# A change to a kernel

A Trainium2 kernel in raw Bass. Each change is traced through the code before it is run; then its result is given, and at the end why.

## The inputs

From the reference program:

~~~python
D_MODEL = 1024
BATCH = 1
SEQ = 512
DEPTH = 2
GRID_W = 64
CTX_LEN = 256
MIX_WIDTH = D_MODEL
F_GROUPS = 4
F_CH = MIX_WIDTH // 2 // F_GROUPS
F_WIDTH = F_GROUPS * F_CH
H_DIFF = 4
DH = MIX_WIDTH // 2 // H_DIFF // 2
DV = 2 * DH
QK_WIDTH = H_DIFF * 2 * DH
ATT_WIDTH = H_DIFF * DV
F0 = 0
Q0 = F0 + F_WIDTH
K0 = Q0 + QK_WIDTH
V0 = K0 + QK_WIDTH
G0 = V0 + ATT_WIDTH
EVEN_IN = G0 + MIX_WIDTH
CONV_WIDTH = MIX_WIDTH
CONV_K = 3
ODD_IN = 4 * CONV_WIDTH
N_EVEN = (DEPTH + 1) // 2
N_ODD = DEPTH // 2
ROPE_BASE = 10000.0
Q_BLOCK = 128
EPS = 1e-6
ATTN_SCALE = DH ** -0.5
HEAD_DIM = 64
A_HEADS = 8
A_KV = 2
B_HEADS = 8
B_KV = 2
C_HEADS = 16
D_FF = 2816
WINDOW = 128
NA_KH = 8
NA_KW = 16
ROPE_THETA = 10000.0
EVEN_IN_2 = (A_HEADS + 2 * A_KV + B_HEADS + 2 * B_KV) * HEAD_DIM
EVEN_OUT = (A_HEADS + B_HEADS) * HEAD_DIM
ODD_IN_2 = 3 * C_HEADS * HEAD_DIM
ODD_OUT = C_HEADS * HEAD_DIM
NEG_INF = -1e30
_drawn_inputs = setup_inputs
def setup_inputs(seed=0):
    out = dict(first_inputs(seed))
    for name, value in second_inputs(seed + 1).items():
        if name != "x":
            out[name + "_2"] = value
    return out
def setup_inputs(seed=0):
    import zlib
    import numpy as np
    out = dict(_drawn_inputs(seed))
    spreads = {}
    factors = {'even_q_norm': 8.0,
     'even_k_norm': 8.0,
     'even_lambda_q1': 8.0,
     'even_subln': 6.927,
     'mix_norm_2': 2.692,
     'a_q_norm_2': 8.0,
     'a_k_norm_2': 8.0,
     'b_sink_2': 64.0,
     'c_rel_bias_2': 7.107}
    for name, (base, spread) in spreads.items():
        noise = np.random.default_rng([zlib.crc32(name.encode()), seed]).standard_normal(out[name].shape)
        drawn = base * np.exp(spread * noise) if base else spread * noise
        out[name] = __import__('jax').numpy.asarray(drawn.astype(out[name].dtype))
    for name, factor in factors.items():
        out[name] = (out[name] * factor).astype(out[name].dtype)
    return out
~~~

## The kernel

This version passes the check below. Parts that the changes do not touch are left out, as marked.

~~~python
import math
from contextlib import ExitStack
import concourse.bass as bass
from concourse import mybir
import numpy as np
P = 128
F32 = mybir.dt.float32
F32R = mybir.dt.float32r
ALU = mybir.AluOpType
ACT = mybir.ActivationFunctionType
AX = mybir.AxisListType
D = 1024
# ... lines 13 to 19 left out
NA_KW = 16
# ... lines 21 to 41 left out
assert all(n % RAW == 0 for _, n in SEGMENTS)
# ... lines 43 to 51 left out
CALLS = []
# ... lines 53 to 68 left out
NEAR = ((0, DH), (DH, P), (3 * DH, P), (5 * DH, DH))
NEAR_CHUNKS = (slice(0, 4, 3), slice(0, 2), slice(1, 3), slice(2, 4))
NEAR_VALUES = [[(0, 0, 2), (3, 0, 1), (1, 1, 2)], [(2, 2, 4), (1, 2, 3), (3, 3, 4)]]
def blocks(ap, first, step):
    block = ap[:, first:first + P]
# ... lines 74 to 84 left out
def build(nc, wstream, vecs, lams, xt, ctxt, cmat, rope, dft, wmask, nmask, nbias, out):
    with ExitStack() as ctx:
# ... lines 87 to 104 left out
        pb = ctx.enter_context(nc.psum_tensor("pb", [P, 8, 512], F32))
        ident, ones, bones, by_pairs, by_partners = (mat[:, i, :] for i in range(5))
        sq = [nb[:, 0, :], nb[:, 1, :]]
        acc, sd, rstd = nb[:, 2, :], nb[:, 3, :], nb[:, 4, :]
        HALF = TOK // 2
        def area(off, a, b):
            return ar[:, off:off + a * b].rearrange("p (a b) -> p a b", a=a)
        def flat(ap):
            return ap.rearrange("p a b -> p (a b)")
        def vcol(name, i=0):
            return vec[:, VEC[name] + i:VEC[name] + i + 1]
        HA = [area(0, KT, KEYS), area(KT * KEYS, KT, KEYS)]
        DFTN = [[area(14336 + 4096 * m + 2048 * s, 4, HALF) for s in range(2)] for m in range(2)]
        FAB = [[area(22528 + 2048 * b + 1024 * s, 4, 256) for s in range(2)] for b in range(2)]
        FU = [[area(26624 + 1024 * b + 512 * s, 1, TOK)[:, 0, :] for s in range(2)] for b in range(2)]
        DFTC = [area(28672 + 256 * s, 1, 256)[:, 0, :] for s in range(2)]
        KA = [area(14336 + 3072 * s, 4, KEYS) for s in range(2)]
        QA = [area(20480 + 2048 * s, 4, TOK) for s in range(2)]
        VA = [area(24576 + 3072 * s, 6, TOK) for s in range(2)]
        PTA = [[area(3072 * b + 1536 * s, 6, 2 * P) for s in range(2)] for b in range(2)]
        YA = [area(6144 + 4096 * s, KT, TOK) for s in range(2)]
        H = [area(4096 * s, KT, TOK) for s in range(2)]
        A_FFN = [area(8192 + JT * TOK * s, JT, TOK) for s in range(2)]
        YO = [area(8192 + 4096 * s, KT, TOK) for s in range(2)]
        E_Q = [[area(8192 + 6144 * g + 2048 * s, 4, TOK) for s in range(2)] for g in range(2)]
        E_K = [[area(8192 + 6144 * g + 4096 + 512 * s, 1, TOK)[:, 0, :] for s in range(2)] for g in range(2)]
        E_VP = [[ar[:, o:o + 8 * P].rearrange("p (s k c) -> p s k c", s=2, k=4)
                 for o in (8192 + 6144 * g + 5120, 20480 + 1024 * g)] for g in range(2)]
        E_PT = [[area(4096 * b + 2048 * s, 4, TOK) for s in range(2)] for b in range(2)]
        Y2 = [area(22528 + 4096 * s, KT, TOK) for s in range(2)]
        O_V = ar[:, 8192:17408].rearrange("p (z k q c) -> p z k q c", z=18, k=4, q=2)
        O_Y = [[ar[:, 8192 + 1024 * hp + TOK * s:8192 + 1024 * hp + TOK * (s + 1)] for hp in range(KT)] for s in range(2)]
        O_QK = [[[area(2048 * b + 1024 * w + 512 * s, 1, TOK)[:, 0, :] for s in range(2)]
                 for w in range(2)] for b in range(2)]
        O_PT = [[area((4096, 25600)[side] + 2048 * s, 4, TOK) for s in range(2)] for side in range(2)]
        O_H = [area(17408 + 4096 * s, KT, TOK) for s in range(2)]
        O_P = [tb[:, :, :].rearrange("p a b -> p (a b)")[:, 3 * P * i:3 * P * (i + 1)] for i in range(10)]
        def bias_buffer(hp):
            if hp % 2:
                return nb[:, 0:2, :].rearrange("p a b -> p (a b)")[:, 0:6 * P]
            return rt[:, 2:4, :].rearrange("p a b -> p (a b)")[:, 2 * P:8 * P]
        def pbuf(u):
            return tb[:, 3 * (u % 2):3 * (u % 2) + 3, :].rearrange("p a b -> p (a b)")
        fold = tiny[:, 56:64]
        ADA_PAIRS = (0, 0, 2, 1, 1, 1, 1, 1, 1, 1, 1, 1, 1, 1, 1, 1, 1)
        V_ORDER = (3, 4, 2, 5, 0, 1)
        SUMS_AT = (9, 13, 17, 20)
        def sum0(u):
            return tiny[:, 32 + u:33 + u]
# ... lines 154 to 159 stand in the diff
        SINK = 3 * P
        def late(v):
            return 2 if v < 14 else 3
        def pair_late(w):
            return [v for v in (w - 3, w - 2) if 0 <= v < 32 and v + late(v) == w]
        def half_side(w):
            return [s for s in (w - 6, w - 5, w - 4)
                    if 0 <= s < 32 and s + 2 + late(s) + (s > 0 and s % 4 == 0) == w]
        V_BANKS = (2, 2)
        PASSES = ((0, 0), (0, 1), (1, 0))
        HI_FIRST = ((0, 0), (1, 0), (0, 1))
        W = (w_hi, w_lo)
        OWN_HOME = {}
        def weights(part, n, t=0):
            if isinstance(t, int) and t == 0 and n in OWN_HOME:
                return ar[:, OWN_HOME[n] + GW * part:OWN_HOME[n] + GW * (part + 1)]
            return W[part][:, n % SPLIT, :]
        OWN_HOME.update({SPL0["odd2_out"] + 2 + i: 17408 + 2 * GW * i for i in range(4)})
        OUT_BANKS = (0, 1, 4, 5, 0, 1, 2, 3)
        OWN_HOME.update({SPL0["even_out"] + 2 + i: 14336 + 2 * GW * i for i in range(5)})
        OWN_HOME.update({SPL0["odd_in"] + 2 + i: 24576 + 2 * GW * i for i in range(2)})
        OWN_HOME.update({SPL0["gate_in"] + 2 + i: 22528 + 2 * GW * i for i in range(2)})
        ROT_BANKS = (4, 7)
        VA_BANKS = (0, 1, 2, 4, 5, 3)
        GAINS = ("q_g", "k_g", "aq_g", "ak_g")
        def gain_of(name, partner=False):
            c = 64 + GAINS.index(name) + (4 if partner else 0)
            return tiny[:, c:c + 1]
        def axial(ap):
            return ap.rearrange("p (h c x) -> p h x c", c=2, x=32)
        def rotated(c):
            return pb[:, ROT_BANKS[calls_before(c, "rope") % 2], :]
        RING0 = COUNT["ada0"] // RAW
        ADA0 = [b.rearrange("p a b -> p (a b)") for b in (raw[:, 0:2, :], raw[:, 2:4, :], tb[:, 4:8, :], rt[:, :, :])]
        s_ada0 = [sem(f"ada0_loaded{p}") for p in range(4)]
        s_raw = [sem(f"raw_loaded{i}") for i in range(RAW)]
        s_apart = sem("first_output_group_loaded")
        APART = rt[:, 0:2, :].rearrange("p a b -> p (a b)")
        def ring_count(g):
            return 16 * (g // RAW + 1 - RING0) - (16 if g % RAW == 0 and g >= RAW0["even_out"] else 0)
        s_hi, s_half = sem("w_hi_split"), sem("w_hi_half_split")
        s_still = sem("still_zero")
        s_split, s_first = sem("w_split"), sem("w_first_half_split")
        s_group = sem("groups_multiplied")
        s_ada = sem("ada_groups_multiplied")
        s_ev = sem("banks_evacuated")
        s_ld = {n: sem("loaded_" + n) for n in ("vec", "mat", "x", "ctx", "rope", "rope2", "dft", "dftc", "x2", "wmask", "lams",
# ... lines 207 to 234 left out
        at = {n: sem("attn_" + n) for n in ("s", "mx", "e", "r", "p0", "p", "t", "hi", "lo", "o", "ob", "osq", "oss",
                                            "oln", "ors", "y", "yhi", "ylo", "dg", "oad", "c")}
        bt = {n: sem("attn2_" + n) for n in ("s", "mx", "e", "sink", "r", "p", "t", "hi", "lo", "o", "yhi", "ylo")}
        ct = {n: sem("attn3_" + n) for n in ("s", "mx", "e", "p", "t", "hi", "lo", "o", "yhi", "y0", "ylo", "qk_hi", "bm", "r")}
# ... lines 239 to 241 left out
        ns = {n: sem(f"norm_{n}") for n in ("sq", "acc", "ss", "ln", "rs", "t", "hi", "lo")}
# ... lines 243 to 255 left out
        def norm0(norm, what):
            def of(k):
                if k == "n6x":
                    return KT if what in ("hi", "lo") else 0
# ... lines 260 to 278 left out
        def _(sp):
# ... lines 280 to 318 left out
        def _(pool):
            pool.memset(still[:, :], 0.0).then_inc(s_still, 1)
            pool.wait_ge(s_still, 1)
            def split(g, n, t=0, guard=True, pairs=False, after=None):
                j = n % RAW
                src, hi, lo = raw[:, j, :], weights(0, n, t), weights(1, n, t)
                if pairs:
                    src = axial(src)
                    hi, lo = (w.rearrange("p (h x c) -> p h x c", x=32, c=2) for w in (hi, lo))
# ... lines 328 to 331 left out
                pool.tensor_scalar(hi, src, 1.0, 1.0, ALU.mult, ALU.mult).then_inc(s_hi, 1)
                pool.wait_ge(s_hi, t * RAW + (n + 1))
                pool.tensor_tensor(lo, src, hi.bitcast(F32), ALU.subtract).then_inc(s_split, 1)
# ... lines 335 to 367 left out
            def sinks(w):
                if w >= 16 + 4:
                    pool.wait_ge(bt["e"], 2 * (w - 4) + 2)
                else:
                    pool.wait_ge(bt["t"], 2 * (w - 4) + 2)
                for side in range(2):
                    h = 4 * side + (w % 16) // 4
                    pool.tensor_tensor(tb[:, P_ROWS[w % 4][side], SINK:SINK + 1], vcol("sink", h), still[:, 1:2],
                                       ALU.add).then_inc(bt["sink"], 1)
            def bias_mask(w):
                hp, j = divmod(w, 4)
                first, step = NEAR[j]
# ... lines 380 to 383 left out
                for side in range(2):
                    pool.tensor_tensor(in_two(O_P[2 * (w % 5) + side][:, 0:2 * P]),
                                       in_two(masks[:, 2 * P * j:2 * P * (j + 1)]),
                                       blocks(bias_buffer(hp), 3 * P * side + first - P * (j - 1), step),
                                       ALU.subtract).then_inc(ct["bm"], 1)
            for seg, groups in SEGMENTS:
# ... lines 390 to 425 left out
                if seg == "even2_out":
                    split(g0, n0)
                    for w in range(32):
# ... lines 429 to 433 left out
                        pool.wait_ge(bt["r"], w + 1)
                        for side in range(2):
                            p = tb[:, P_ROWS[w % 4][side], (0 if w < 16 else SINK - n):(n if w < 16 else SINK)]
                            pool.tensor_scalar(p, p, tiny[:, 40 + 2 * (w % 4) + side:41 + 2 * (w % 4) + side], 1.0,
                                               ALU.mult, ALU.mult).then_inc(bt["p"], 1)
# ... lines 439 to 441 left out
                if seg == "odd2_qk":
# ... lines 443 to 447 left out
                    pool.wait_ge(ns["lo"], norm0("n6", "lo") + KT)
# ... lines 449 to 472 left out
        def _(pe):
# ... lines 474 to 478 left out
            def group(bank, n, rhs, ready=None, t=0, kn=KT, k0=0, first=True, last=True,
                      middle=None):
                arrived(n, t)
                for k in range(kn):
# ... lines 483 to 486 left out
                    for i, (a, b) in enumerate(PASSES):
                        mm = pe.matmul(pb[:, bank, :], weights(a, n, t)[:, k * P:(k + 1) * P], rhs(b, k0 + k),
                                       start=(first and k == 0 and i == 0),
                                       stop=(last and k == kn - 1 and i == 2))
                mm.then_inc(s_group, 1)
            def side_by_side(many, tile_no, n, rhs, norm, halves=False):
# ... lines 493 to 496 left out
                for k in range(KT // 2):
                    h_ready(norm, "hi")(k)
# ... lines 499 to 518 left out
            def sum_squares_late(norm, bank=7):
                pe.wait_ge(ns["acc"], norm0(norm, "acc") + KT - 1)
                pe.matmul(pb[:, bank, :], ones, acc, start=True, stop=False)
                pe.wait_ge(ns["sq"], norm0(norm, "sq") + KT)
                pe.matmul(pb[:, bank, :], ones, sq[(KT - 1) % 2], start=False, stop=True).then_inc(ns["ss"], 1)
            def sum_squares(norm, bank=7, n=TOK):
                pe.wait_ge(ns["acc"], norm0(norm, "acc") + KT)
                pe.matmul(pb[:, bank, 0:n], ones, acc[:, 0:n], start=True, stop=True).then_inc(ns["ss"], 1)
            def h_ready(norm, part="lo"):
# ... lines 528 to 557 left out
            def fold_rows(src, bank):
                for q in range(4):
                    mm = pe.matmul(pb[:, bank, 8 * q:8 * q + 8], src[:, q * P:(q + 1) * P], fold, start=True, stop=True)
# ... lines 561 to 605 left out
            def qk_extra(c):
                _, _, gain, _, roped, n = CALLS[c]
# ... lines 608 to 676 left out
            def scores_a(u):
                h, t = divmod(u, 4)
# ... lines 679 to 681 left out
                for i, (a, b) in enumerate(PASSES):
                    for n0, n1, bank in ((0, TOK, 4), (TOK, KEYS, 5)):
                        for m in range(2):
                            rows = slice(64 * m, 64 * m + 64)
                            mm = pe.matmul(pb[:, bank + 2 * m, 0:n1 - n0], QA[a][rows, h, t * P:(t + 1) * P],
# ... lines 687 to 689 left out
            def turn_a(u):
                pe.wait_ge(at["p"], u + 1)
                for half in range(2):
                    if u == 14 and half == 1:
                        even_out_part(0, 2, 3)
                    if u >= 1:
                        pe.wait_ge(at["lo"], 2 * (u - 1) + half + 1)
# ... lines 697 to 702 left out
            def values_a(p, part):
                h, t0 = p // 2, 2 * (p % 2) * P
                if part == 0:
                    pe.wait_ge(at["lo"], 4 * p + 4)
# ... lines 707 to 714 left out
            def out_sums_a(h):
                pe.wait_ge(at["oad"], h + 1)
                pe.wait_ge(at["lo"], min(8 * h + 15, 32))
# ... lines 718 to 793 left out
            def ffn(name):
# ... lines 795 to 803 left out
                with pe.Fori(0, 2) as t:
                    for m in range(4):
                        bank_free(t0 + 44 + m, t * 4)
                        for c in range(3):
                            pe.wait_ge(ft["alo"], JT * i + min(8 * c + 8, JT))
                            group(m, n0 + 44 + 3 * m + c, lambda b, k: A_FFN[b][:, k, :], None, t * 12,
                                  kn=min(8, JT - 8 * c), k0=8 * c, first=(c == 0), last=(c == 2))
                if FFN_NEXT[name] == "n8":
                    sum_squares_late(FFN_NEXT[name])
            ffn("ffn0")
            def even2_tile(m):
                bank_free(TILE0["even2"] + m)
                def extras():
                    if m == 1:
                        sum_squares("n3", 5)
                    if 1 <= m <= 10:
                        qk_extra(12 + m - 1)
                group(m % 4, SPL0["even2"] + m, lambda b, k: H[b][:, k, :], h_ready("n3") if m == 0 else None,
                      middle=extras)
            for m in range(11):
                even2_tile(m)
            def turn_v(i):
                pe.wait_ge(s_ev, TILE0["even2"] + 11 + i)
                if i == 1:
                    pe.wait_ge(s_vlo, 4)
                for t in range(4):
                    mm = pe.transpose(pb[:, V_BANKS[i], t * P:(t + 1) * P], tb[:, 6 + i, t * P:(t + 1) * P], ident)
                mm.then_inc(s_vt, 1)
            def pair_b(w):
                return w // 16, (w % 16) // 4, w % 4
            def scores_b(w):
                g, i, j = pair_b(w)
                if 2 <= w < 18:
                    pe.wait_ge(bt["e"], 2 * (w - 2) + 2)
                elif w >= 18:
                    pe.wait_ge(bt["mx"], w - 1)
                lo, hi = (0, 4) if g == 0 else (chunks_of(j)[0], chunks_of(j)[-1] + 1)
                for q, (a, b) in enumerate(PASSES):
                    for side in range(2):
                        rows = slice(64 * side, 64 * side + 64)
                        mm = pe.matmul(pb[:, S_BANKS[w % 2][side], 0:(hi - lo) * P],
                                       E_Q[g][a][rows, i, j * P:(j + 1) * P], E_K[g][b][rows, lo * P:hi * P],
                                       start=(q == 0), stop=(q == 2))
                        if q == 2:
                            mm.then_inc(bt["s"], 1)
            def turn_b(w):
                g, i, j = pair_b(w)
                for side in range(2):
# ... lines 852 to 862 stand in the diff
            BANDED = [[(1, 0, 2), (0, 0, 2), (2, 1, 2)], [(2, 2, 4), (3, 2, 4), (1, 2, 3)]]
            def values_b(half, side):
                head = half // 2
                g = head // 4
                pe.wait_ge(bt["lo"], 4 * half + 2 + side + 1)
                if side == 0 and half % 2 == 0 and head >= 1:
                    pe.wait_ge(bt["ylo"], head)
                pieces = (BANDED if g else GLOBAL)[half % 2]
                for c, (k, q0, q1) in enumerate(pieces):
                    for q, (a, b) in enumerate(PASSES):
                        mm = pe.matmul(pb[:, 2, q0 * P:q1 * P], E_VP[g][a][:, side, k, :],
                                       E_PT[side][b][:, k, q0 * P:q1 * P],
                                       start=(side == 0 and c == 0 and q == 0),
                                       stop=(side == 1 and c == len(pieces) - 1 and q == 2))
                if side == 1:
                    mm.then_inc(bt["o"], 1)
            pe.wait_ge(s_ev, TILE0["even2"] + 10)
            pe.wait_ge(s_qlo, 17)
            def out_piece(m, k0, k1):
                arrived(SPL0["even2_out"] + m)
                for k in range(k0, k1):
                    pe.wait_ge(bt["ylo"], k + 1)
                    for i, (a, b) in enumerate(PASSES):
                        mm = pe.matmul(pb[:, m, :], weights(a, SPL0["even2_out"] + m)[:, k * P:(k + 1) * P],
                                       Y2[b][:, k, :], start=(k == 0 and i == 0), stop=(k == KT - 1 and i == 2))
                if k1 == KT:
                    mm.then_inc(s_group, 1)
            for w in range(32 + 5):
                if w == 1:
                    pe.wait_ge(s_qm, 21)
                if w == 2:
                    pe.wait_ge(s_qm, 22)
                if w == 16:
                    pe.wait_ge(s_qlo, 22)
                if w < 32:
                    scores_b(w)
                if w == 0:
                    turn_v(0)
                if w == 1:
                    even2_tile(11)
                if w == 2:
                    turn_v(1)
                for v in pair_late(w):
                    turn_b(v)
                if w == 4:
                    pe.wait_ge(s_vlo, 6)
                for s in half_side(w):
                    values_b(s // 2, s % 2)
                if w == 34:
                    pe.wait_ge(bt["mx"], 31)
# ... lines 913 to 921 left out
            for half in range(2):
# ... lines 923 to 926 left out
                for i in range(4):
                    n = SPL0["odd2_v"] + 4 * half + i
                    arrived(n)
                    for kk in range(2):
                        k = 2 * i + kk
                        if half == 0:
                            pe.wait_ge(ns["lo"], norm0("n6x", "lo") + k + 1)
# ... lines 934 to 946 left out
            def scores_c(w):
                hp, j = divmod(w, 4)
# ... lines 949 to 951 left out
                first, step = NEAR[j]
                qq, kk = O_QK[hp % 2]
                for i, (a, b) in enumerate(PASSES):
                    for side in range(2):
                        rows = slice(64 * side, 64 * side + 64)
                        mm = pe.matmul(in_two(pb[:, C_BANKS[side], 0:2 * P]), qq[a][rows, j * P:(j + 1) * P],
                                       blocks(kk[b][rows, :], first, step), start=(i == 0), stop=(i == 2))
                        if i == 2:
                            mm.then_inc(ct["s"], 1)
            def turn_c(w):
                for side in range(2):
                    n = 2 * w + side
                    pe.wait_ge(ct["p"], n + 1)
                    if n >= 3:
                        pe.wait_ge(ct["lo"], n - 2)
# ... lines 967 to 971 left out
            def values_c(half, side):
                hp, which = divmod(half, 2)
                pe.wait_ge(ct["lo"], 4 * half + 2 + side + 1)
# ... lines 975 to 984 left out
            def qk_piece(n):
                m, piece = divmod(n, 4)
                if piece == 0:
                    pe.wait_ge(s_ev, TILE0["odd2_qk"] + (m - 1 if m > 1 else -4))
                    arrived(SPL0["odd2_qk"] + m)
                    if m == 0:
                        pe.wait_ge(ns["lo"], norm0("n6", "lo") + KT)
# ... lines 992 to 1037 left out
        def _(act):
# ... lines 1039 to 1045 left out
            def norm_rstd(norm, bank=7, n=TOK, dst=rstd):
# ... lines 1047 to 1049 left out
                act.activation(sd[:, 0:n], pb[:, bank, 0:n], ACT.Ln, scale=1.0 / D, bias=eps_col)\
                    .then_inc(ns["ln"], 1)
                act.wait_ge(ns["ln"], norm0(norm, "ln") + 1)
                act.activation(dst[:, 0:n], sd[:, 0:n], ACT.Exp, scale=-0.5).then_inc(ns["rs"], 1)
            def norm_hi(norm, k, dst, t_in, shift=None):
                act.wait_ge(ns["t"], norm0(norm, "t") + k + 1)
                if shift is None:
                    act.activation(dst, t_in, ACT.Copy).then_inc(ns["hi"], 1)
                else:
                    act.activation(dst, t_in, ACT.Identity, bias=shift).then_inc(ns["hi"], 1)
# ... lines 1060 to 1081 left out
            for k in range(KT):
                scale, shift = par[:, 16 + k:17 + k], par[:, 32 + k:33 + k]
                if k % 2:
                    if k >= 2:
                        act.wait_ge(ns["lo"], k - 1)
                    act.activation(pb[:, 3, :], x[:, k, :], ACT.Identity, scale=scale, bias=shift).then_inc(s_odd, 1)
                act.activation(HA[0][:, k, 0:TOK], x[:, k, :], ACT.Identity, scale=scale, bias=shift)\
                    .then_inc(ns["hi"], 1)
# ... lines 1090 to 1100 left out
            act.wait_ge(ns["lo"], norm0("n0c", "lo") + 8)
# ... lines 1102 to 1127 left out
            def qk_square(c, bank):
                n = CALLS[c][5]
                act.activation(sq[n != TOK][:, 0:n], pb[:, bank, 0:n], ACT.Square).then_inc(s_qsq, 1)
            def qk_rotate(c, bank):
                out = rotated(c)
                for i in range(4):
                    to, of = 32 * i, 32 * (i ^ 1)
                    ins = act.activation(out[to:to + 32, :], pb[of:of + 32, bank, :], ACT.Copy,
# ... lines 1136 to 1148 left out
            def qk_hi_part(c, dst):
                act.wait_ge(s_qm, c + 1)
                act.activation(dst, tb[:, 4, 0:CALLS[c][5]], ACT.Copy).then_inc(s_qhi, 1)
# ... lines 1152 to 1180 left out
            def turned_hi(v, half):
                act.wait_ge(at["t"], 2 * v + half + 1)
                act.activation(PTA[v // 2 % 2][0][:, 3 * half:3 * half + 3, (v % 2) * P:(v % 2) * P + P],
                               pb[:, 2 + half, 0:3 * P].rearrange("p (a b) -> p a b", a=3),
                               ACT.Copy).then_inc(at["hi"], 1)
# ... lines 1186 to 1231 left out
            def next_norm(norm, m, evacuated):
                act.wait_ge(s_ev, evacuated)
                if norm == "n6":
                    gain = vcol("mix_g", 8 + m)
                    act.activation(inner(H[0][:, m, :]), inner_columns(x[:, m, :]), ACT.Copy, scale=gain)
                    act.activation(edges(H[0][:, m, :]), edge_columns(x[:, m, :]), ACT.Copy, scale=gain)\
                        .then_inc(ns["hi"], 1)
                if norm in LATER:
# ... lines 1240 to 1242 left out
                    act.activation(tile(H[0], m), xtile(m), ACT.Copy, scale=scale).then_inc(ns["hi"], 1)
            def tail(norm, tile0):
# ... lines 1245 to 1247 left out
                if norm == "n1":
                    norm_rstd(norm, 3, dst=pb[:, 4, :])
                elif norm != "n3":
                    norm_rstd(norm)
            def hi_tiles(norm, shift=None, permute=False):
                for k in range(KT):
                    act.wait_ge(ns["t"], norm0(norm, "t") + k + 1)
                    dst, src = H[0][:, k, :], pb[:, 5 + k % 2, :] if norm == "n1" else tb[:, k % 2, :]
                    if permute:
                        dst, src = col_order(O_H[0][:, k, :]), by_column(src)
                    if permute and k == 6:
                        v_rows_hi(0)
                    if shift is None:
                        act.activation(dst, src, ACT.Copy).then_inc(ns["hi"], 1)
                    else:
                        act.activation(dst, src, ACT.Identity, bias=par[:, shift + k:shift + k + 1])\
                            .then_inc(ns["hi"], 1)
# ... lines 1265 to 1277 left out
                        act.wait_ge(s_ev, t * 4 + (t0 + 2 * j + 1))
                        act.activation(tb[:, 2 + j, :], tb[:, j, :], ACT.Silu).then_inc(ft["s"], 1)
                        act.wait_ge(ft["a"], t * 2 + (JT * i + j + 1))
                        act.activation(tile(A_FFN[0], t * 2 + j), tb[:, 6 + j, :], ACT.Copy)\
                            .then_inc(ft["ahi"], 1)
                act.preload_act_table_set(LN_EXP)
                tail(nxt, t0 + 44)
            ffn("ffn0")
            dest = {0: E_Q[0][0][:, 0, :], 1: E_Q[0][0][:, 1, :], 2: E_Q[0][0][:, 2, :], 3: E_Q[0][0][:, 3, :],
                    4: E_K[0][0], 5: E_K[1][0], 6: E_Q[1][0][:, 0, :], 7: E_Q[1][0][:, 1, :],
                    8: E_Q[1][0][:, 2, :], 9: E_Q[1][0][:, 3, :]}
            c = 12
            for m in range(10):
                act.wait_ge(s_group, SPL0["even2"] + m + 1)
                if CALLS[c][2] is not None:
                    qk_square(c, m % 4)
                qk_rotate(c, m % 4)
                if m > 0:
                    qk_hi_part(c - 1, dest[m - 1])
                if CALLS[c][2] is not None:
                    qk_root(c)
                if m == 0:
                    act.wait_ge(s_eps, 1)
                    act.wait_ge(s_qrs, 2 * calls_before(c, "norm") + 2)
                    norm_rstd("n3", 5, dst=acc)
                c += 1
            qk_hi_part(21, dest[9])
            wm = nb[:, 1, 0:3 * P]
            act.dma_start(wm, wmask).then_inc(s_ld["wmask"], 16)
            def v_hi(i):
                act.wait_ge(s_vt, i + 1)
                act.wait_ge(s_zero, 2 * (i + 1))
                for side in range(2):
                    cols = slice(64 * side, 64 * side + 64)
                    act.activation(E_VP[i][0][:, side, :, cols],
                                   pb[:, V_BANKS[i], :].rearrange("p (k c) -> p k c", k=4)[:, :, cols], ACT.Copy)\
                        .then_inc(s_vhi, 1)
            for w in range(32 + 6):
                for s in half_side(w - 1):
                    if s % 4 == 3:
                        head = s // 4
                        act.wait_ge(bt["o"], 2 * head + 2)
                        act.activation(Y2[0][:, head, :], pb[:, 2, :], ACT.Copy).then_inc(bt["yhi"], 1)
                for v in pair_late(w):
                    j = v % 4
                    c0, cs = (0, 4) if v < 16 else (chunks_of(j)[0], len(chunks_of(j)))
                    if v % 2 == 0 and v >= 4:
                        act.wait_ge(bt["o"], v // 2 - 1)
                    for side in range(2):
# ... lines 1327 to 1333 stand in the diff
                    n = TOK if g == 0 else P * len(chunks_of(j))
                    act.wait_ge(bt["mx"], w + 1)
                    if w == 3:
                        act.wait_ge(s_vt, 2)
                    if g == 1:
                        act.wait_ge(bt["sink"], 2 * (w - 16) + 2)
                    elif w >= 4:
                        act.wait_ge(bt["t"], 2 * (w - 4) + 2)
                    for side in range(2):
                        p, col = tb[:, P_ROWS[w % 4][side], (0 if g == 0 else SINK - n):(n if g == 0 else SINK + 1)], \
                            2 * (w % 4) + side
                        act.activation(p, pb[:, S_BANKS[w % 2][side], 0:n] if g == 0 else p, ACT.Exp,
                                       bias=tiny[:, 8 + col:9 + col], accum_out=tiny[:, 16 + col:17 + col])\
                            .then_inc(bt["e"], 1)
                if w in (0, 2):
                    v_hi(w // 2)
            tail("n4", TILE0["even2_out"])
            act.dma_start(rt[:, 0:3, :].rearrange("p a b -> p (a b)")[:, 0:8 * P], nmask)\
                .then_inc(s_ld["nmask"], 16)
            ffn("ffn1")
            ffn("ffn2")
            def v_rows_hi(half):
                act.wait_ge(s_group, SPL0["odd2_v"] + 4 * half + 4)
                for t in range(4):
                    act.activation(O_V[:, 8 * half + 2:8 * half + 10, t, 0, :],
                                   pb[:, 4 * half + t, :].rearrange("p (z c) -> p z c", z=8), ACT.Copy,
                                   scale=rcol[:, t:t + 1]).then_inc(s_vhi, 1)
            act.wait_ge(s_csum, 1)
            act.activation(tiny[:, 48:52], pb[:, 6, 0:4], ACT.Ln, scale=1.0 / D, bias=eps_col).then_inc(s_rcol, 1)
            act.wait_ge(s_rcol, 1)
            act.activation(rcol, tiny[:, 48:52], ACT.Exp, scale=-0.5).then_inc(s_rcol, 1)
            act.wait_ge(s_rcol, 2)
            hi_tiles("n6", permute=True)
            v_rows_hi(1)
            def load_bias(hp):
                act.dma_start(bias_buffer(hp).rearrange("p (h c) -> p h c", h=2),
                              nbias[2 * hp:2 * hp + 2].rearrange("h p c -> p h c")).then_inc(s_nb[hp % 2], 16)
            def qk_hi(m):
                i, w = divmod(m, 2)
                if i >= 2:
                    act.wait_ge(ct["s"], 8 * (i - 1))
                act.wait_ge(s_group, SPL0["odd2_qk"] + m + 1)
                act.activation(O_QK[i % 2][w][0], pb[:, m % 2, :], ACT.Copy, scale=-SCALE if w == 0 else 1.0)\
                    .then_inc(ct["qk_hi"], 1)
            load_bias(0)
            load_bias(1)
            qk_hi(0)
            qk_hi(1)
            for w in range(32 + 5):
                if w % 2 == 1 and (w + 3) // 2 < 16:
                    qk_hi((w + 3) // 2)
                if w >= 6 and w % 2 == 0:
                    half = (w - 6) // 2
                    hp, which = divmod(half, 2)
# ... lines 1388 to 1398 left out
                if 2 <= w < 34:
# ... lines 1400 to 1403 left out
                    for side in range(2):
                        n = 2 * v + side
                        act.wait_ge(ct["t"], n + 1)
                        act.activation(O_PT[side][0][:, NEAR_CHUNKS[j], j * P:(j + 1) * P],
                                       in_two(pb[:, CT_BANKS[n % 3], 0:2 * P]),
                                       ACT.Copy).then_inc(ct["hi"], 1)
                if w < 32:
                    hp, j = divmod(w, 4)
# ... lines 1412 to 1425 left out
        def _(dve):
# ... lines 1427 to 1468 left out
            def norm_now(norm, k, src, rs, scale, t_buf):
                if k >= 2:
                    dve.wait_ge(ns["lo"], norm0(norm, "lo") + k - 1)
                dve.scalar_tensor_tensor(t_buf, src, scale, rs, ALU.mult, ALU.mult).then_inc(ns["t"], 1)
            def norm_lo(norm, k, dst_lo, dst_hi, t_buf, shift=None):
                dve.wait_ge(ns["hi"], norm0(norm, "hi") + k + 1)
                if shift is None:
                    dve.wait_ge(ns["t"], norm0(norm, "t") + k + 1)
                    dve.tensor_tensor(dst_lo, t_buf, dst_hi, ALU.subtract).then_inc(ns["lo"], 1)
                else:
                    dve.wait_ge(ns["t"], norm0(norm, "t") + k + 1)
                    dve.scalar_tensor_tensor(dst_lo, t_buf, shift, dst_hi, ALU.add, ALU.subtract)\
                        .then_inc(ns["lo"], 1)
            dve.wait_ge(s_xr, KT)
            def n0_even(k):
                if k >= 2:
                    dve.wait_ge(ns["lo"], k - 1)
                dve.tensor_scalar(pb[:, 2, :], x[:, k, :], par[:, 16 + k:17 + k], par[:, 32 + k:33 + k],
                                  ALU.mult, ALU.add).then_inc(s_even, 1)
            def n0_lo(k):
                dve.wait_ge(s_odd if k % 2 else s_even, k // 2 + 1)
                dve.wait_ge(ns["hi"], k + 1)
                dve.tensor_tensor(HA[1][:, k, 0:TOK], pb[:, 2 + k % 2, :], HA[0][:, k, 0:TOK].bitcast(F32),
                                  ALU.subtract).then_inc(ns["lo"], 1)
# ... lines 1493 to 1524 left out
            for m in range(6):
# ... lines 1526 to 1531 left out
                if 1 <= m < 5:
                    g = m - 1
                    for half in range(2):
                        dve.wait_ge(s_fab_hi, 2 * g + half + 1)
                        dst = [FAB[g % 2][s][:, 2 * half:2 * half + 2, :].rearrange("p a b -> p (a b)")
                               for s in range(2)]
                        dve.tensor_tensor(dst[1], pb[:, 4 + half, :], dst[0].bitcast(F32), ALU.subtract)\
# ... lines 1539 to 1547 left out
            def qk_gain(c, bank):
                _, _, gain, scale, roped, n = CALLS[c]
# ... lines 1550 to 1553 left out
                if not roped:
                    dve.wait_ge(s_qsq, calls_before(c, "norm") + 1)
                    dve.tensor_scalar(tb[:, 5, 0:n], pb[:, bank, 0:n], scale, None, ALU.mult).then_inc(s_qcx, 1)
# ... lines 1557 to 1560 left out
                dve.scalar_tensor_tensor(tb[:, 1, :], pb[:, bank, :], scale, rt[:, 0 if gain is not None else 2, :],
# ... lines 1562 to 1573 left out
            def qk_done(c, evacuated):
                _, _, gain, scale, roped, n = CALLS[c]
# ... lines 1576 to 1594 left out
            def qk_lo_part(c, hi, lo):
                dve.wait_ge(s_qhi, c + 1)
                dve.tensor_tensor(lo, tb[:, 4, 0:CALLS[c][5]], hi.bitcast(F32), ALU.subtract).then_inc(s_qlo, 1)
# ... lines 1598 to 1613 left out
            def v_part_lo(n):
                t = V_ORDER[n]
                bank = VA_BANKS[t]
                dve.wait_ge(s_vhi, n + 1)
                dve.tensor_tensor(VA[1][:, t, :], pb[:, bank, :], VA[0][:, t, :].bitcast(F32), ALU.subtract)\
                    .then_inc(s_ev if bank < 4 else s_vlo, 1)
# ... lines 1620 to 1629 left out
            def turned_lo(v, half):
                cols = slice((v % 2) * P, (v % 2) * P + P)
                dst = [PTA[v // 2 % 2][part][:, 3 * half:3 * half + 3, cols] for part in range(2)]
                dve.wait_ge(at["hi"], 2 * v + half + 1)
                dve.tensor_tensor(dst[1], pb[:, 2 + half, 0:3 * P].rearrange("p (a b) -> p a b", a=3),
                                  dst[0].bitcast(F32), ALU.subtract).then_inc(at["lo"], 1)
# ... lines 1636 to 1699 left out
            def update(norm, m, bank, scale, permute=False):
                xm, src = xtile(m), pb[:, bank, :]
# ... lines 1702 to 1704 left out
            def tail(norm, seg, groups_per_tile, group0, tile0, scale, permute=False, bank0=0, banks=None):
# ... lines 1706 to 1710 left out
                for m in range(8):
# ... lines 1712 to 1715 left out
                    if norm == "n6":
                        dve.wait_ge(ns["hi"], norm0("n6x", "hi") + m + 1)
                        dve.wait_ge(s_ev, tile0 + m + 1)
                        hi, gain = H[0][:, m, :].bitcast(F32), vcol("mix_g", 8 + m)
                        dve.scalar_tensor_tensor(inner(H[1][:, m, :]), inner_columns(x[:, m, :]), gain, inner(hi),
                                                 ALU.mult, ALU.subtract)
                        for side in range(2):
                            ins = dve.scalar_tensor_tensor(edges(H[1][:, m, :])[:, side], edge_columns(x[:, m, :])[:, side],
                                                           gain, edges(hi)[:, side], ALU.mult, ALU.subtract)
                        ins.then_inc(ns["lo"], 1)
                    if norm in LATER:
                        gain, i = LATER[norm]
                        dve.wait_ge(ns["hi"], norm0(norm, "hi") + m + 1)
                        dve.wait_ge(s_ev, tile0 + m + 1)
                        dve.scalar_tensor_tensor(H[1][:, m, :], x[:, m, :], vcol(gain, i + m),
                                                 H[0][:, m, :].bitcast(F32), ALU.mult, ALU.subtract)\
                            .then_inc(ns["lo"], 1)
# ... lines 1733 to 1742 left out
            def norm_tiles(norm, scale, shift=None, permute=False):
                dve.wait_ge(ns["rs"], norm0(norm, "rs") + 1)
                root, t_buf = (pb[:, 4, :], pb[:, 5:7, :]) if norm == "n1" else (rstd, tb[:, 0:2, :])
                for k in range(KT + 1):
                    if k < KT:
                        norm_now(norm, k, x[:, k, :], root, scale(k), t_buf[:, k % 2, :])
                    if k >= 1:
                        q = k - 1
                        lo, hi, t_in = H[1][:, q, :], H[0][:, q, :].bitcast(F32), t_buf[:, q % 2, :]
                        if permute:
                            lo, hi, t_in = col_order(O_H[1][:, q, :]), col_order(O_H[0][:, q, :].bitcast(F32)), \
# ... lines 1754 to 1756 left out
                        norm_lo(norm, q, lo, hi, t_in, None if shift is None else shift(q))
# ... lines 1758 to 1841 left out
            wm = nb[:, 1, 0:3 * P]
            minus_sink = tiny[:, 48:56].rearrange("p (s i) -> p s i", s=2)
            def reciprocals(v):
                c = 2 * (v % 4)
                dve.wait_ge(bt["e"], 2 * v + 2)
                dve.reciprocal(tiny[:, 40 + c:42 + c], tiny[:, 16 + c:18 + c]).then_inc(bt["r"], 1)
            for w in range(32 + 6):
                if 1 <= w < 17 and w != 2:
                    reciprocals(w - 1)
                if w < 32:
                    g, i, j, c = w // 16, (w % 16) // 4, w % 4, 2 * (w % 4)
                    dve.wait_ge(bt["s"], 2 * w + 2)
                    s0, s1 = S_BANKS[w % 2]
                    if g == 0:
                        dve.tensor_reduce(tiny[:, 8 + c:10 + c], pb[:, s0:s1 + 1, :], AX.X, ALU.max, negate=True)\
                            .then_inc(bt["mx"], 1)
                    else:
                        cs = chunks_of(j)
                        n, first = P * len(cs), (cs[0] - j + 1) * P
                        if w == 16:
                            dve.wait_ge(s_ld["wmask"], 16)
                        dve.wait_ge(bt["t"], 2 * (w - 4) + 2)
                        b = 32 + 2 * (w % 2)
                        for side in range(2):
                            link(dve.tensor_tensor_reduce(tb[:, P_ROWS[w % 4][side], SINK - n:SINK],
                                                          pb[:, S_BANKS[w % 2][side], 0:n], wm[:, first:first + n],
                                                          1.0, -3.0e38, ALU.add, ALU.max,
                                                          tiny[:, b + side:b + side + 1]))
                        dve.scalar_tensor_tensor(tiny[:, 8 + c:10 + c], tiny[:, b:b + 2], -1.0, minus_sink[:, :, i],
                                                 ALU.mult, ALU.min).then_inc(bt["mx"], 1)
                if 17 <= w < 33:
                    reciprocals(w - 1)
                if w == 1:
                    v_lo(0)
                    reciprocals(1)
                    v_copy(1)
                if w == 3:
                    v_lo(1)
                for s in half_side(w - 1):
                    if s % 4 == 3:
                        head = s // 4
                        dve.wait_ge(bt["yhi"], head + 1)
                        dve.tensor_tensor(Y2[1][:, head, :], pb[:, 2, :], Y2[0][:, head, :].bitcast(F32),
                                          ALU.subtract).then_inc(bt["ylo"], 1)
                for v in pair_late(w):
                    j = v % 4
                    c0, cs = (0, 4) if v < 16 else (chunks_of(j)[0], len(chunks_of(j)))
                    for side in range(2):
# ... lines 1890 to 1896 stand in the diff
            ffn("ffn2")
            def v_rows_lo(half):
                for t in range(4):
                    dve.wait_ge(s_vhi, 10 + 4 * half + t + 1)
                    dst = [O_V[:, 8 * half + 2:8 * half + 10, t, s, :] for s in range(2)]
                    dve.scalar_tensor_tensor(dst[1], pb[:, 4 * half + t, :].rearrange("p (z c) -> p z c", z=8),
                                             rcol[:, t:t + 1], dst[0].bitcast(F32), ALU.mult, ALU.subtract)\
                        .then_inc(s_ev, 1)
            norm_tiles("n6", lambda k: vcol("mix_g", 8 + k), permute=True)
            v_rows_lo(1)
            def qk_lo(m):
                i, w = divmod(m, 2)
                dve.wait_ge(ct["qk_hi"], m + 1)
                dve.scalar_tensor_tensor(O_QK[i % 2][w][1], pb[:, m % 2, :], -SCALE if w == 0 else 1.0,
                                         O_QK[i % 2][w][0].bitcast(F32), ALU.mult, ALU.subtract)\
                    .then_inc(s_ev, 1)
            qk_lo(0)
            qk_lo(1)
            for w in range(32 + 5):
                if w % 2 == 1 and (w + 3) // 2 < 16:
                    qk_lo((w + 3) // 2)
                if w >= 6 and w % 2 == 0:
                    half = (w - 6) // 2
                    hp, which = divmod(half, 2)
                    dve.wait_ge(ct["yhi"], 2 * half + 2)
                    cols = slice(2 * P * which, 2 * P * (which + 1))
                    for side in range(2):
                        rows = slice(64 * side, 64 * side + 64)
                        dve.tensor_tensor(nb[rows, 2, 0:2 * P], pb[0:64, 7, 2 * P * side:2 * P * (side + 1)],
                                          O_Y[0][hp][rows, cols].bitcast(F32), ALU.subtract).then_inc(ct["y0"], 1)
                    for side in range(2):
                        rows = slice(64 * side, 64 * side + 64)
                        dve.wait_ge(ct["y0"], 2 * half + side + 1)
                        dve.tensor_tensor(O_Y[1][hp][rows, cols], pb[64:128, 7, 2 * P * side:2 * P * (side + 1)],
                                          nb[rows, 2, 0:2 * P], ALU.add).then_inc(ct["ylo"], 1)
                if w < 32:
                    j, c = w % 4, 2 * (w % 4)
                    n = 2 * P
                    dve.wait_ge(ct["s"], 2 * w + 2)
                    dve.wait_ge(ct["bm"], 2 * w + 2)
                    for side in range(2):
                        p = O_P[2 * (w % 5) + side][:, 0:n]
                        dve.tensor_tensor_reduce(p, pb[:, C_BANKS[side], 0:n], p, 1.0, 3.0e38, ALU.add, ALU.min,
                                                 tiny[:, 8 + c + side:9 + c + side]).then_inc(ct["mx"], 1)
                if 2 <= w < 34:
                    v = w - 2
                    j = v % 4
                    for side in range(2):
                        dst = [O_PT[side][part][:, NEAR_CHUNKS[j], j * P:(j + 1) * P] for part in range(2)]
                        n = 2 * v + side
                        dve.wait_ge(ct["hi"], n + 1)
                        dve.tensor_tensor(dst[1], in_two(pb[:, CT_BANKS[n % 3], 0:2 * P]),
                                          dst[0].bitcast(F32), ALU.subtract).then_inc(ct["lo"], 1)
# ... lines 1950 to 1960 left out
def constants():
# ... lines 1962 to 1991 left out
    for j, (first, step) in enumerate(NEAR):
        for b in range(2):
            token = first + step * b + k
# ... lines 1995 to 1999 left out
def kernel(**inputs):
# ... lines 2001 to 2041 left out
    wstream = np.concatenate([parts[name] for name, _ in SEGMENTS])
# ... lines 2043 to 2059 left out
    for cc in range(NA_KW):
        for r in range(ROWS):
            first = 32 + (NA_KW - 1) - NA_KW - cc
            nb_[:, cc, r] = rel[:, ROWS - 1 - r:2 * ROWS - 1 - r, first:first + 3 * NA_KW].transpose(0, 2, 1)
# ... lines 2064 to 2077 left out
~~~

## The check

Each version is built for the chip and then run in the instruction-level simulator with its race detector on. The run must end, and the outputs must be finite and agree with the reference within bounds. A version can fail by a data race, a semaphore race, a deadlock, NaN or inf, wrong values, a read of memory that it has not written, or a refusal by the build. The simulator fills memory that was never written with NaN and refuses most reads of bytes that still belong to an earlier tile.

## Change 1, to the kernel above

~~~diff
--- before.py
+++ after.py
@@ -154,6 +154,21 @@
         C_WIN = tb[:, 3, 0:KT * 38].rearrange("p (k c) -> p k c", k=KT)
         S_BANKS = ((0, 1), (4, 5))
         T_BANKS = (3, 6, 7)
+        def turned(n):
+            w, side = divmod(n, 2)
+            if w < 16:
+                return T_BANKS[n % 3], 0, n - 3
+            a, b, c = T_BANKS[2], T_BANKS[0], T_BANKS[1]
+            if w % 4 == 0:
+                return a, 2 * P * side, max(2 * w - 4, 29)
+            if w % 4 == 1:
+                return (c, 0, 2 * w - 3) if side else (b, 0, max(2 * w - 5, 30))
+            if w % 4 == 2:
+                return (b, 0, 2 * w - 2) if side else (a, 0, 2 * w - 3)
+            return c, 2 * P * side, 2 * w - 3
+        def turn_place_b(n, width):
+            bank, first, _ = turned(n)
+            return pb[:, bank, first:first + width]
         C_BANKS = (4, 5)
         CT_BANKS = (2, 3, 6)
         P_ROWS = ((5, 3), (0, 1), (2, 4), (6, 7))
@@ -852,11 +867,11 @@
                     n = 2 * w + side
                     pe.wait_ge(bt["p"], n + 1)
                     if n >= 3:
-                        pe.wait_ge(bt["lo"], n - 2)
+                        pe.wait_ge(bt["lo"], turned(n)[2] + 1)
                     cs = 4 if g == 0 else len(chunks_of(j))
                     off = 0 if g == 0 else SINK - cs * P
                     for c in range(cs):
-                        mm = pe.transpose(pb[:, T_BANKS[n % 3], c * P:(c + 1) * P],
+                        mm = pe.transpose(turn_place_b(n, cs * P)[:, c * P:(c + 1) * P],
                                           tb[:, P_ROWS[w % 4][side], off + c * P:off + (c + 1) * P], ident)
                     mm.then_inc(bt["t"], 1)
             GLOBAL = [[(k, 2 * half, 2 * half + 2) for k in range(4)] for half in range(2)]
@@ -1327,7 +1342,7 @@
                         n = 2 * v + side
                         act.wait_ge(bt["t"], n + 1)
                         act.activation(E_PT[side][0][:, c0:c0 + cs, j * P:(j + 1) * P],
-                                       pb[:, T_BANKS[n % 3], 0:cs * P].rearrange("p (a b) -> p a b", a=cs),
+                                       turn_place_b(n, cs * P).rearrange("p (a b) -> p a b", a=cs),
                                        ACT.Copy).then_inc(bt["hi"], 1)
                 if w < 32:
                     g, j = w // 16, w % 4
@@ -1890,7 +1905,7 @@
                         n = 2 * v + side
                         dst = [E_PT[side][part][:, c0:c0 + cs, j * P:(j + 1) * P] for part in range(2)]
                         dve.wait_ge(bt["hi"], n + 1)
-                        dve.tensor_tensor(dst[1], pb[:, T_BANKS[n % 3], 0:cs * P].rearrange("p (a b) -> p a b", a=cs),
+                        dve.tensor_tensor(dst[1], turn_place_b(n, cs * P).rearrange("p (a b) -> p a b", a=cs),
                                           dst[0].bitcast(F32), ALU.subtract).then_inc(bt["lo"], 1)
             tail("n4", "even2_out", 1, SPL0["even2_out"], TILE0["even2_out"], lambda m: 1.0)
             ffn("ffn1")
~~~

### Trace

1. Hunks in order.
- Hunk 1 adds `turned(n)`, which returns bank, first column and the predecessor in `n`, and `turn_place_b(n, width)`, a slice of `pb`. With `T_BANKS = (3, 6, 7)`, the names mean a=7, b=3, c=6.
- Hunk 2, PE `turn_b`: the wait on `bt["lo"]` becomes `turned(n)[2] + 1`, and the transpose output moves to `turn_place_b`.
- Hunk 3, ACT: the copy into `E_PT[side][0]` reads the new place.
- Hunk 4, DVE: the subtract into `E_PT[side][1]` reads the new place.

2. First half, w < 16. `turned` gives `T_BANKS[n % 3], 0, n - 3`, so the wait is `n - 2` and the slice starts at column 0. Width is 4*128 = 512, one bank. Bank, columns and wait are identical to the old code.

3. Widths in the second half. `chunks_of` is left out. `BANDED` shows k=0 used by q 0-1, k=1 by q 0-2, k=2 by q 1-3 and k=3 by q 2-3. So j=0 and j=3 have two chunks (256 columns), and j=1 and j=2 have three (384). For j=0 and j=3, side 1 starts at `2 * P * side` = 256 and ends at 512, inside the bank. For j=1 and j=2 the slice is 0:384. No overlap of columns and no overrun.

4. Does each predecessor name the last user of the bank? The last first-half users are n=29 in bank 7 (29%3=2), n=30 in bank 3 and n=31 in bank 6.
- w=16: bank 7, max(28, 29) = 29, wait lo >= 30. Correct.
- w=17: side 0 in bank 3, max(29, 30) = 30; side 1 in bank 6, 31. Correct.
- w=18: side 0 in bank 7, 33 (w=16 side 1, and lo >= 34 covers n=32 too); side 1 in bank 3, 34 (w=17 side 0). Correct.
- w=19: bank 6, 35 (w=17 side 1). Correct.
- w=20: bank 7, 36 (w=18 side 0). w=21: side 0 in bank 3, 37; side 1 in bank 6, 39. Correct.
- w=31, last: bank 6, 59, which is w=29 side 1. Correct.
Bytes are never overwritten before DVE has read them.

5. Can the new waits close a cycle? The closest predecessor is three back: n=36 on 33, n=37 on 34, n=38 on 35. The others are further away: n=32 waits on 29, n=40 on 36. No wait is tighter than the old `n - 2`. In DVE's iteration 19, `bt["t"]` >= 32 needs pair 15, which PE turned in its iteration 18. There is no new cycle.

6. Operands. ACT and DVE still take one PSUM input each, with fp32 reads, and `rearrange` with a=2 or 3 divides 256 or 384 evenly. PE transposes stay within one bank at offsets of 128 columns. A transpose's clearing of written bits over the whole bank does not erase side 0's data, since only bits are cleared and these places do not accumulate. Legal.

7. Question: what orders PE against ACT when the two sides share a bank? Take w=16, n=32 and n=33, both in bank 7. `pair_late(19)` gives v=16.
- PE: n=32 waits `bt["p"]` >= 33 and lo >= 30, writes columns 0:256, and raises `bt["t"]` to 33. n=33 then waits only `bt["p"]` >= 34 and lo >= 30, the latter already met, and writes columns 256:512 of bank 7.
- ACT: for n=32 it waits `bt["t"]` >= 33 and reads columns 0:256 of bank 7.
No wait of n=33 depends on `bt["hi"]` or `bt["lo"]` of n=32, and ACT does not ask for `bt["t"]` >= 34 before side 0. `bt["p"]` comes from Pool, whose printed work for a pair scales side 0 then side 1 after one wait on `bt["r"]`, so it does not depend on ACT's read. A PE write and an ACT read of one bank are unordered, on all partitions.

8. Does the old code avoid this? There n=32 was in bank 3+ (32%3=2, bank 7) and n=33 in bank 3, so consecutive sides never shared a bank. The removed separation is what kept the engines apart. The Trainium skill's PSUM page says any two of TensorE, ScalarE and VectorE on one bank and quadrant at once collide, disjoint columns included, and that hardware does not arbitrate. Disjoint columns therefore do not close the question.

9. Question: does DVE also meet ACT there? After ACT's n=32 copy raises `bt["hi"]` to 33, DVE may read columns 0:256 of bank 7 for its subtract. ACT goes on to n=33, needing only `bt["t"]` >= 34, and reads columns 256:512 of bank 7. Nothing orders these two reads. The same page counts reads against reads, ScalarE with VectorE, as a collision. The pattern repeats at w=19 in bank 6, w=20 in bank 7, and so on to w=31: eight pairs.

10. Other pairs. For j=1 the sides lie in banks 3 and 6, for j=2 in banks 7 and 3. The predecessors' lo waits order PE behind both readers, so only j=0 and j=3 are exposed. After the loop, bank 6 holds n=62 and n=63, bank 3 ends with n=61. `out_piece` writes bank `m`, but its calls at lines 913 to 921 are left out. Nothing is concluded from them.

11. Weighing. Addresses, predecessor counts and semaphore totals are right, so wrong values and deadlock look unlikely. What remains is the sharing of banks 7 and 6 by two sides with no ordering among PE, ACT and DVE, first met at pair 16. It is unordered on every schedule, and an actual overlap is likely once ACT is already waiting on `bt["t"]`. The forecast is a PSUM bank conflict. The doubt is whether the check treats disjoint columns of one bank as conflicting; if it compares bytes only, the version would pass.

Verdict before the run: it fails with a data race (chance of passing: 37 in 100).

### Result

The version failed with a data race.

~~~text
PsumBankConflict: PSUM bank conflict (core 0): Activation READ(pb) and the earlier PE WRITE(pb) both use PSUM bank 7, partitions 0-31, and nothing orders them: the earlier instruction is PE instruction #4881 and engine Activation is only synchronized with PE instructions through #4879.
Prior Instruction I-5858 :  PE Matmult out=[dt.float32@pb_set+3968:[[4096, 128], [1, 128]]] in=[dt.float32@mat_set:[[640, 128], [1, 128]], dt.float32@tb_set+1792:[[4096, 128], [1, 128]]] start_tensor_calc=True stop_tensor_calc=True is_transpose=True tile_size=(128, 128) tile_position=(0, 0)  update:S[attn2_t]++1
Current Instruction I-10765 : ACT Activation wait:S[attn2_t]>=33 out=[dt.float32r@ar_set:[[30720, 128], [512, 2], [1, 128]]] in=[dt.float32@pb_set+3584:[[4096, 128], [1, 256]], 0, 1, 0] func=ActivationFunctionType.Copy  update:S[attn2_hi]++1
~~~

## Trying a fix

Step 7 found this: Activation, at `attn2_t` 33, reads `pb` from 3584 (n=32), while PE #4881 writes 3968, n=33's second chunk in bank 7; Activation knows PE through #4879. Sharing pairs need ACT after both turns, and DVE after both copies because of step 9.

~~~diff
--- before.py
+++ after.py
@@ -170,4 +170,6 @@
             bank, first, _ = turned(n)
             return pb[:, bank, first:first + width]
+        def bank_done(n):
+            return n + 2 if n >= 32 and n % 8 in (0, 6) else n + 1
         C_BANKS = (4, 5)
         CT_BANKS = (2, 3, 6)
@@ -1341,5 +1343,5 @@
                     for side in range(2):
                         n = 2 * v + side
-                        act.wait_ge(bt["t"], n + 1)
+                        act.wait_ge(bt["t"], bank_done(n))
                         act.activation(E_PT[side][0][:, c0:c0 + cs, j * P:(j + 1) * P],
                                        turn_place_b(n, cs * P).rearrange("p (a b) -> p a b", a=cs),
@@ -1905,5 +1907,5 @@
                         n = 2 * v + side
                         dst = [E_PT[side][part][:, c0:c0 + cs, j * P:(j + 1) * P] for part in range(2)]
-                        dve.wait_ge(bt["hi"], n + 1)
+                        dve.wait_ge(bt["hi"], bank_done(n))
                         dve.tensor_tensor(dst[1], turn_place_b(n, cs * P).rearrange("p (a b) -> p a b", a=cs),
                                           dst[0].bitcast(F32), ALU.subtract).then_inc(bt["lo"], 1)
~~~

For all eight sharing pairs, PE now finishes both sides before ACT reads, and ACT finishes both before DVE reads. The second side's turn waits only for `bt["p"]` and an earlier pair's `bt["lo"]`, so no cycle closes, and no total changes. The remaining risk is `out_piece` in left-out lines: bank 6 now ends with n=63 instead of n=61, and an earlier wait there may be too small. That risk is likely modest. Chance of passing: 82 in 100.

The patched version passed the check.

The pass confirms that the two new waits suffice together and that the left-out `out_piece` calls raise nothing in the check; no run tested the `bt["hi"]` wait alone, and the patched version was not run on a chip. The patch cures the fault and keeps the change's places and predecessors. In the eight sharing pairs it gives up the overlap of ACT's side 0 copy with side 1's turn, and of DVE's side 0 subtract with ACT's side 1 copy.

## Why change 1 failed

Before the change, `T_BANKS[n % 3]` gave consecutive sides different banks, so a wait for one side's own count was enough.

The rule is the Trainium skill's PSUM page: two engines that access one bank and quadrant at the same time collide even at disjoint columns, and the hardware does not arbitrate. By that page, overlapping accesses on a chip raise an error and can give wrong data; this version was not run on one.

The trace in hindsight. The forecast was right, and step 7 decided it.

Step 5 is false in "The others are further away: n=32 waits on 29": 32 - 29 = 3, the same distance as n=36 on 33. Its conclusion stands, because no wait is tighter than the old one. Step 8's "bank 3+" for n=32 is wrong; its own bracket gives bank 7.

The doubt in step 11, whether disjoint columns count, is settled: the checker reports the bank. Step 9's second fault, DVE reading against ACT's next read, was never reported by a run; the patched version orders it through `bt["hi"]`. Step 10 finds only j=0 and j=3 exposed, which are the pairs that the repair covers; it leaves `out_piece` open, because its calls are left out.

To carry over. When a change packs two pieces of work into one PSUM bank and quadrant at separate columns, check that every engine touching one piece is ordered against the other engines' accesses to the other piece; a wait that covers only its own columns is not enough.
